# A change to a kernel

A Trainium2 kernel in Tile. Each change is traced through the code before it is run; then its result is given, and at the end why.

## The inputs

From the reference program:

~~~python
D_MODEL = 1024
BATCH = 1
SEQ = 512
DEPTH = 2
N_A_LAYERS = DEPTH // 2
N_B_LAYERS = DEPTH - N_A_LAYERS
D_SSM = D_MODEL
SSM_GROUP = 16
N_GROUPS = D_SSM // SSM_GROUP
STATE = 64
N_HEADS = 16
HEAD_DIM = 64
D_ATT = N_HEADS * HEAD_DIM
D_FF = 2816
CONV_W = 3
Q_BLOCK = 128
EPS = 1e-6
DT_MIN = 1e-3
DT_MAX = 1e-1
kernel_name = "yoco_s5_stickbreaking_convffn"
_drawn_inputs = setup_inputs
def setup_inputs(seed: int = 0) -> dict:
    key = jax.random.key(seed)
    ks = jax.random.split(key, 24)
    f32 = jnp.float32
    nrm = lambda k, shape, s: jax.random.normal(k, shape, f32) * s
    n_idx = jnp.arange(STATE, dtype=f32)
    return {
        "x": jax.random.normal(ks[0], (BATCH, SEQ, D_MODEL), f32),
        "norm_mix": 1.0 + nrm(ks[1], (DEPTH, D_MODEL), 0.02),
        "norm_ffn": 1.0 + nrm(ks[2], (DEPTH, D_MODEL), 0.02),
        "norm_kv": 1.0 + nrm(ks[3], (D_MODEL,), 0.02),
        "norm_final": 1.0 + nrm(ks[4], (D_MODEL,), 0.02),
        "ssm_w_in": nrm(ks[5], (N_A_LAYERS, D_MODEL, D_SSM), D_MODEL ** -0.5),
        "ssm_a_re": -0.5 * jnp.exp(nrm(ks[6], (N_A_LAYERS, N_GROUPS, STATE), 0.05)),
        "ssm_a_im": math.pi * n_idx + nrm(ks[7], (N_A_LAYERS, N_GROUPS, STATE), 0.01),
        "ssm_log_dt": jax.random.uniform(ks[8], (N_A_LAYERS, N_GROUPS), f32,
                                         minval=math.log(DT_MIN), maxval=math.log(DT_MAX)),
        "ssm_b_re": nrm(ks[9], (N_A_LAYERS, N_GROUPS, STATE, SSM_GROUP), (2 * SSM_GROUP) ** -0.5),
        "ssm_b_im": nrm(ks[10], (N_A_LAYERS, N_GROUPS, STATE, SSM_GROUP), (2 * SSM_GROUP) ** -0.5),
        "ssm_c_re": nrm(ks[11], (N_A_LAYERS, N_GROUPS, SSM_GROUP, STATE), (2 * STATE) ** -0.5),
        "ssm_c_im": nrm(ks[12], (N_A_LAYERS, N_GROUPS, SSM_GROUP, STATE), (2 * STATE) ** -0.5),
        "ssm_d": nrm(ks[13], (N_A_LAYERS, N_GROUPS, SSM_GROUP), 1.0),
        "ssm_w_glu": nrm(ks[14], (N_A_LAYERS, D_SSM, 2 * D_MODEL), D_SSM ** -0.5),
        "kv_w": nrm(ks[15], (D_MODEL, 2 * D_ATT), D_MODEL ** -0.5),
        "attn_w_q": nrm(ks[16], (N_B_LAYERS, D_MODEL, D_ATT), D_MODEL ** -0.5),
        "attn_w_o": nrm(ks[17], (N_B_LAYERS, D_ATT, D_MODEL), D_ATT ** -0.5),
        "ffn_w_up": nrm(ks[18], (DEPTH, D_MODEL, 2 * D_FF), D_MODEL ** -0.5),
        "ffn_conv_w": nrm(ks[19], (DEPTH, CONV_W, 1, D_FF), CONV_W ** -0.5),
        "ffn_conv_b": nrm(ks[20], (DEPTH, D_FF), 0.01),
        "ffn_w_down": nrm(ks[21], (DEPTH, D_FF, D_MODEL), D_FF ** -0.5),
    }
def setup_inputs(seed=0):
    import zlib
    import numpy as np
    out = dict(_drawn_inputs(seed))
    spreads = {}
    factors = {'norm_mix': 5.397,
     'norm_ffn': 2.792,
     'norm_kv': 5.365,
     'norm_final': 2.871,
     'ssm_a_re': 8.0,
     'ssm_b_re': 3.203,
     'ssm_b_im': 3.168,
     'ssm_c_re': 3.215,
     'ssm_c_im': 3.161,
     'ffn_conv_b': 8.0}
    for name, (base, spread) in spreads.items():
        noise = np.random.default_rng([zlib.crc32(name.encode()), seed]).standard_normal(out[name].shape)
        drawn = base * np.exp(spread * noise) if base else spread * noise
        out[name] = __import__('jax').numpy.asarray(drawn.astype(out[name].dtype))
    for name, factor in factors.items():
        out[name] = (out[name] * factor).astype(out[name].dtype)
    return out
~~~

## The kernel

This version passes the check below. Parts that the changes do not touch are left out, as marked.

~~~python
from contextlib import ExitStack
import concourse.bass as bass
import concourse.tile as tile
from concourse import mybir
from concourse._compat import with_exitstack
F32 = mybir.dt.float32
F32R = mybir.dt.float32r
I32 = mybir.dt.int32
AF = mybir.ActivationFunctionType
ALU = mybir.AluOpType
E = mybir.EngineType
MUL, ADD, SUB, MAX, MIN = ALU.mult, ALU.add, ALU.subtract, ALU.max, ALU.min
PSUM = bass.MemoryType.PSUM
DRAM = bass.MemoryType.DRAM
P = 128
S = 512
KT = 8
NH = 16
FT = 22
FF_CHUNKS = ((0, 8), (8, 15), (15, 22))
# ... lines 21 to 28 stand in the diff
SPLIT = 4
STF = 2
XD = ((0, 1), (1, 2), (2, 4), (4, 6), (6, 8))
SQS = (0, 0, 1, 1, 1, 1, 0, 4)
TAB0 = 9
TSUM = 4
SQ = 3
MAGIC = 12582912.0
NMIX0, NFFN0, NKV, NMIX1, NFFN1, NFIN = range(6)
def bc(ap, axis, shape):
    return ap.unsqueeze(axis).to_broadcast(shape)
@with_exitstack
def trunk(ctx: ExitStack, tc: tile.TileContext, A, out):
    nc = tc.nc
    V, SC, PE, GP = nc.vector, nc.scalar, nc.tensor, nc.gpsimd
    const = ctx.enter_context(tc.tile_pool(name="const", bufs=1))
    wp = ctx.enter_context(tc.tile_pool(name="wp", bufs=3))
    tp = ctx.enter_context(tc.tile_pool(name="tp", bufs=1))
    sm = ctx.enter_context(tc.tile_pool(name="sm", bufs=2))
    dr = ctx.enter_context(tc.tile_pool(name="dr", bufs=3, space=DRAM))
    cur = {}
    class Work:
        def __init__(self, name, **bufs):
            self.name, self.bufs = name, bufs
        def __enter__(self):
            self.pool = tc.tile_pool(name=self.name, bufs=1)
            cur["w"] = (self.pool.__enter__(), self.bufs)
        def __exit__(self, *a):
            self.pool.__exit__(*a)
    ps = ctx.enter_context(tc.tile_pool(name="ps", bufs=1, space=PSUM))
    used = []
    def banks_by_tag(**bufs):
        ids = sorted(range(8), key=lambda i: max([n for n, u in enumerate(used) if u == i], default=-1))
        cur["p"] = {}
        for tag, n in bufs.items():
            cur["p"][tag], ids = ids[:n], ids[n:]
    def T(name, dt=F32, tag=None):
        if tag in TP:
            return tp.tile([P, S], dt, tag=tag, name=name, bufs=TP[tag])
        pool, bufs = cur["w"]
        return pool.tile([P, S], dt, tag=tag, name=name, bufs=bufs[tag])
    def TB(name, dt=F32):
        return tp.tile([P, 2 * S], dt, tag="tb", name=name, bufs=3)
    def wide(name, n, tag):
        pool, bufs = cur["w"]
        return pool.tile([P, n * S], F32, tag=tag, name=name, bufs=bufs[tag])
    def N(name, tag, bufs):
        return sm.tile([P, S], F32, tag=tag, name=name, bufs=bufs)
    def B(name, tag="b"):
        ids = cur["p"][tag]
        ids.append(ids.pop(0))
        used.append(ids[-1])
        return ps.tile([P, S], F32, tag=f"b{ids[-1]}", name=name, bufs=1)
    def mm(o, lhsT, rhs, start, stop):
        PE.matmul(o, lhsT=lhsT, rhs=rhs, start=start, stop=stop, skip_group_check=True)
    def stt(o, a, s, b, op0, op1, eng=None):
        (eng or V).scalar_tensor_tensor(out=o, in0=a, scalar=s, in1=b, op0=op0, op1=op1)
    def tt(o, a, b, op, eng=None):
        (eng or V).tensor_tensor(out=o, in0=a, in1=b, op=op)
# ... lines 88 to 93 left out
    nc.sync.dma_start(out=par, in_=A["par"])
    cst = par[:, 0:48].rearrange("p (i k) -> p i k", i=6)
    x = const.tile([P, KT, S], F32, name="x")
    for k0, k1 in XD:
        nc.sync.dma_start(out=x[:, k0:k1], in_=A["xT"][:, k0:k1])
    ident = const.tile([P, P], F32, name="ident")
    ones = const.tile([P, P], F32, name="ones")
    GP.memset(ones, 1.0)
    def gcol(i, k):
        return cst[:, i, k:k + 1]
    def load_raw(src, cols, name="w", dma=None):
        raw = wp.tile([P, 8 * P], F32, tag="raw", name=name + "r", bufs=3)[:, :cols * P]
        (dma or nc.sync).dma_start(out=raw, in_=src)
        return raw
    def load_split(src, cols, gain=None, name="w", dma=None):
        raw = load_raw(src, cols, name, dma)
        if gain is not None:
            i, ks = gain if isinstance(gain, tuple) else (gain, slice(0, KT))
            g = cst[:, i, ks]
            n = ks.stop - ks.start
            r3 = raw.rearrange("p (k n) -> p k n", k=n)
            tt(r3, r3, bc(g, 2, [P, n, 8 * P // n]), MUL)
        return split_w(raw, cols, name)
    def split_w(raw, cols, name="w"):
        hi = split_hi(raw, cols, name)
        return hi, split_lo(raw, hi, cols, name)
    def split_hi(raw, cols, name):
        hi = wp.tile([P, 8 * P], F32R, tag="hi", name=name + "h")[:, :cols * P]
        SC.copy(out=hi, in_=raw)
        return hi
    def split_lo(raw, hi, cols, name):
        lo = wp.tile([P, 8 * P], F32R, tag="lo", name=name + "l")[:, :cols * P]
        tt(lo, raw, hi, SUB)
        return lo
    def gemm(bank, w, xs, k0=0, k1=KT, first=None, last=None):
        hi, lo = w
        for k in range(k0, min(k1, len(xs))):
            xh, xl = xs[k]
            c = slice(k * P, (k + 1) * P)
            mm(bank, hi[:, c], xh, k == 0 if first is None else first, False)
            mm(bank, hi[:, c], xl, False, False)
            mm(bank, lo[:, c], xh, False, k == k1 - 1 if last is None else last)
    def split_x(k, gain, perm=False):
        xk = x[:, k]
        if k < 5:
            h, l = T("xh", F32R, "ta"), T("xl", F32R, "ta")
        else:
            b = TB("xhl", F32R)
            h, l = b[:, 0:S], b[:, S:2 * S]
        ho, lo_ = h, l
        if perm:
            xk = xk.rearrange("p (c j) -> p j c", j=8)
            ho = h.rearrange("p (j c) -> p j c", j=8)
            lo_ = l.rearrange("p (j c) -> p j c", j=8)
        if gain is None:
            SC.copy(out=ho, in_=xk)
            tt(lo_, xk, ho, SUB)
        else:
            SC.activation(out=ho, in_=xk, func=AF.Copy, scale=gcol(gain, k))
            stt(lo_, xk, gcol(gain, k), ho, MUL, SUB)
        return h, l
    def rstd(b, stag="st"):
# ... lines 156 to 165 left out
        for n in range(3):
            q = sm.tile([P, 4], F32, name="sq2")
            tt(q, r, r, MUL)
            stt(q, q, -0.5, v, MUL, MUL)
            r2 = sm.tile([P, 4], F32, name=f"sr{n + 1}")
            stt(r2, q, 1.5, r, ADD, MUL)
            r = r2
        dg = N("dg", "sq", 1)
        dg3 = dg.rearrange("p (a c) -> p a c", c=P)
        tt(dg3, bc(ident, 1, [P, 4, P]), bc(r, 2, [P, 4, P]), MUL)
        b2 = B("rbp", stag)
        mm(b2, ones, dg, True, True)
        rb = N("rb", "rb", 1)
        SC.copy(out=rb, in_=b2)
        return rb, r
    class Stat:
        def __init__(self):
            self.acc = None
        def add(self, k):
            sq = N("sq", "sq", 1) if self.acc is not None else N("acc", "acc", 1)
            SC.activation(out=sq, in_=x[:, k], func=AF.Square)
            if self.acc is None:
                self.acc = sq
            else:
                tt(self.acc, self.acc, sq, ADD)
        def finish(self, stag="st"):
            b = B("stat", stag)
            for i in range(4):
                mm(b[:, i:i + 1], self.acc[:, i * P:(i + 1) * P], ones[:, 0:1], True, True)
            return rstd(b, stag)
    def s5(st_next):
        banks_by_tag(st=1, u=2, g=2, kb=1, v=1, y=1)
        with tc.tile_pool(name="s5", bufs=1) as sp, ExitStack() as wctx:
            def L(name, shape, bufs=None, dt=F32):
                return sp.tile([P] + shape, dt, name=name, **({"bufs": bufs} if bufs else {}))
            ldt, are, aim = par[:, 48:80], par[:, 80:112], par[:, 112:144]
            sd, eye16 = par[:, 144:152], par[:, 152:168]
            nid = L("nid", [P], dt=F32R)
            SC.preload_act_table_set("gelu_apprx_tanh_and_others")
            def halves(t):
                return t[:, 0:S], t[:, S:2 * S]
            def T16(name, tag):
                return T(name, tag=tag).rearrange("p (a h) -> p a h", h=16)
            b3, c3 = L("b3", [32, 3, 16]), L("c3", [32, 3, 16])
            def v4(t, a=4):
                return t.rearrange("p (a b) -> p a b", a=a)
            u8s, ys = [], []
# ... lines 213 to 240 stand in the diff
            w_load(2, nc.sync)
# ... lines 242 to 261 stand in the diff
                    for i in range(HALVES):
                        while len(u8s) < (0, 5, 6, 7)[i]:
                            yield
                        if k == 0:
                            accs[i] = B("gl", ("st", "u", "u", "g")[i])
                        for e in range(2):
                            w = [t[:, (2 * i + e) * P:(2 * i + e + 1) * P] for t in (his[k // 2], los[k // 2])]
                            gemm(accs[i], w, ys[k + e:], k1=1, first=k + e == 0, last=False)
                            yield
                while True:
                    yield
            raws, his, los = [], [], []
            def load(k):
                raw = wp.tile([P, 8 * P], F32, tag="raw", name="wvr", bufs=3)
                for i in range(0, HALVES, 2):
                    GP.dma_start(out=raw[:, i * 2 * P:(i + 2) * 2 * P].rearrange("p (h c) -> p h c", h=2),
                                 in_=A["w_glu"][i // 2, :, :, k * P:(k + 2) * P].rearrange("h p c -> p h c"))
                raws.append(raw)
            def prep_hi(n):
                for j in range(len(his), min(len(his) + n, 3)):
                    his.append(split_hi(raws[j], 8, "wv"))
            def prep_lo():
                for j in range(len(los), len(his)):
                    los.append(split_lo(raws[j], his[j], 8, "wv"))
            def fill(n):
                for _ in range(n):
                    next(pe)
# ... lines 289 to 295 stand in the diff
                u8 = T("u8", tag="ta")
                nc.sync.dma_start(out=u8, in_=us.rearrange("j h g c -> (j h) (g c)"))
                u8s.append(u8)
            def evac(now=True):
                while len(u8s) < (len(bus) if now else evac.ready):
                    u_out(len(u8s))
                evac.ready = len(bus)
            evac.ready = 0
            fill(PRE[0])
            bst = B("stat", "st")
            for k in range(KT - 1, SQ - 1, -1):
                tt(sqs[k - SQ], sqs[k - SQ], sqs[k], ADD)
            for k in range(SQ):
                for i in range(4):
                    mm(bst[:, i:i + 1], sqs[k][:, i * P:(i + 1) * P], ones[:, 0:1], i + k == 0, k == SQ - 1)
                fill(STF)
            small, blocks = [], []
            def s32(dt=F32):
                i = len(small)
                if i % 16 == 0:
                    blocks.append(T("small", tag=("rv", "xv", "y8")[i // 16]))
                small.append(blocks[-1][:, 32 * (i % 16):32 * (i % 16) + 32])
# ... lines 318 to 323 left out
            def exp_acc(z):
# ... lines 325 to 327 left out
                stt(r, k, -0.693359375, zc, MUL, ADD)
                stt(r, k, 2.12194440054690583e-4, r, MUL, ADD)
                cs = [1.0 / 5040, 1.0 / 720, 1.0 / 120, 1.0 / 24, 1.0 / 6, 0.5, 1.0]
                ts(p, r, cs[0])
                for c in cs[1:]:
                    stt(p, p, c, r, ADD, MUL)
# ... lines 334 to 336 left out
                stt(o, p, 1.0, e.bitcast(F32), ADD, MUL)
# ... lines 338 to 343 left out
            stt(r, k, -1.5703125, ph, MUL, ADD)
            stt(r, k, -4.837512969970703125e-4, r, MUL, ADD)
            stt(r, k, -7.54978995489188e-8, r, MUL, ADD)
# ... lines 347 to 350 left out
            for c in sc_[1:]:
                stt(sn, sn, c, r2, ADD, MUL)
            stt(sn, sn, 1.0, r, ADD, MUL)
            cc_ = [-1.0 / 3628800, 1.0 / 40320, -1.0 / 720, 1.0 / 24, -0.5]
            ts(cs_, r2, cc_[0])
            for c in cc_[1:]:
                stt(cs_, cs_, c, r2, ADD, MUL)
# ... lines 358 to 367 left out
            sq = op2(b0, sg, MUL)
            cq = op2(sg, sq, SUB)
            cosp = op2(op2(cs_, cq, MUL), op2(sn, sq, MUL), SUB)
            sinp = op2(op2(sn, cq, MUL), op2(cs_, sq, MUL), ADD)
# ... lines 372 to 376 left out
            stt(t0, den, -1.0, rden, MUL, MUL)
            stt(rden, t0, 2.0, rden, ADD, MUL)
# ... lines 379 to 381 left out
            fi = op2(op2(op2(abi, are, MUL), op2(am1, aim, MUL), SUB), rden, MUL)
            def cmul(xr, xi, yr, yi, o_r, o_i, tmp):
                ta, tb = tmp
                tt(ta, xr, yr, MUL)
                tt(tb, xi, yi, MUL)
                tt(o_r, ta, tb, SUB)
                tt(ta, xr, yi, MUL)
                tt(tb, xi, yr, MUL)
                tt(o_i, ta, tb, ADD)
# ... lines 391 to 396 left out
            pt1, pt2 = (t[:, 0:128].rearrange("p (a b) -> p a b", b=4) for t in halves(wide("pt", 3, "k")))
            for lo, n in ((2, 1), (3, 2), (5, 4)):
                b_ = lo - 1
                sh = [P, 32, n]
                cmul(pwr[:, :, 1:1 + n], pwi[:, :, 1:1 + n],
                     pwr[:, :, b_:b_ + 1].to_broadcast(sh), pwi[:, :, b_:b_ + 1].to_broadcast(sh),
                     pwr[:, :, lo:lo + n], pwi[:, :, lo:lo + n], (pt1[:, :, :n], pt2[:, :, :n]))
# ... lines 404 to 407 left out
            pt1, pt2 = (t[:, 0:256].rearrange("p (a b) -> p a b", b=8) for t in halves(wide("pt", 3, "k")))
# ... lines 409 to 411 left out
            GP.memset(bdr, 0.0)
            GP.memset(bdi, 0.0)
            for g2 in range(2):
                rows, cols = slice(64 * g2, 64 * g2 + 64), slice(g2, 32, 2)
                SC.copy(out=bdr[rows, :, cols], in_=b3[rows, :, 0])
                SC.activation(out=bdi[rows, :, cols], in_=b3[rows, :, 1], func=AF.Copy, scale=-1.0)
            for t in (b3, c3):
                tt(t[:, :, 2], t[:, :, 2], t[:, :, 0], SUB)
                stt(t[:, :, 1], t[:, :, 1], -1.0, t[:, :, 0], MUL, SUB)
            rb, _ = rstd(bst)
            fill(PRE[1])
# ... lines 423 to 430 left out
            ra, rb_ = s32(), s32()
            for i in range(8):
                er, ei = rot[:, i, 0], rot[:, i, 1]
                tt(ra, er, er, MUL)
                tt(rb_, ei, ei, MUL)
                tt(rot[:, i + 1, 0], ra, rb_, SUB)
                stt(rot[:, i + 1, 1], er, 2.0, ei, MUL, MUL)
            tb = L("tb", [2, 32, 64])
            V.memset(tb[:, 0, :, 0:1], 1.0)
            V.memset(tb[:, 1, :, 0:1], 0.0)
            sp2 = wctx.enter_context(tc.tile_pool(name="s5w", bufs=2))
            zeroed = {"kx": sp2.tile([P, 240], F32, name="kx", bufs=1), "mt": sp2.tile([P, 256], F32, name="mt", bufs=1)}
            GP.memset(zeroed["kx"][:, 0:112], 0.0)
            GP.memset(v4(zeroed["mt"])[:, :, 0:1].rearrange("p q o -> p (q o)"), 0.0)
            sh8 = [P, 4, 8, 16]
            def v5(t):
                return t.rearrange("p (a e h) -> p a e h", a=4, e=8)
            def rotations():
# ... lines 449 to 456 stand in the diff
                    tt(tb[:, 0, :, n:2 * n], q1[:, 0], q2[:, 1], SUB)
                    tt(tb[:, 1, :, n:2 * n], q1[:, 1], q2[:, 0], ADD)
                    yield
            turned = {}
            def turn_products(n):
                q = T("tq", tag="tq").rearrange("p (i r q c) -> p i r q c", i=2, r=2, q=4)
                for i in range(2):
                    for j in range(4):
                        SC.activation(out=q[:, i, :, j], in_=tb[:, :, 4 * n + j, :32], func=AF.Copy,
                                      scale=rot[:, 8, i, 4 * n + j:4 * n + j + 1])
                turned[n] = q
            def turn_sums(n):
                pr, q = slice(4 * n, 4 * n + 4), turned.pop(n)
                tt(tb[:, 0, pr, 32:64], q[:, 0, 0], q[:, 1, 1], SUB)
                tt(tb[:, 1, pr, 32:64], q[:, 0, 1], q[:, 1, 0], ADD)
            unit = {}
            def products(m3, pw3, n, e0):
                pr = slice(4 * n, 4 * n + 4)
                k3 = wide("k", 3, "k")
# ... lines 476 to 482 left out
            def op_c(n):
                k3 = products(c3, pwc3, n, 0)
                cm = TB("cm")
                sums(cm, k3)
                unit[n]["c"] = halves(cm)
            def kk(n):
                cmr, cmn = unit[n]["c"]
                bk = B("kk", "kb")
                for q in range(4):
                    o = bk[32 * q:32 * q + 32, 0:128]
                    mm(o, bdr[:, 4 * n + q], v4(cmr)[:, q], True, False)
                    mm(o, bdi[:, 4 * n + q], v4(cmn)[:, q], False, True)
                kx = zeroed["kx"]
                SC.copy(out=kx[:, 112:240], in_=bk[:, 0:128])
                unit[n]["kx"] = kx
            def kx_(n):
                kx = unit[n].pop("kx")
                stt(kx[:, 112:128], eye16, sd[:, n:n + 1], kx[:, 112:128], MUL, ADD)
# ... lines 501 to 505 left out
                mt8 = sp2.tile([P, 8, 128], F32, name="m8", bufs=1)
# ... lines 507 to 509 left out
            def op_b(n):
                unit[n] = {}
                bn = wide("bn", 2, "bn")
                unit[n]["b"] = halves(bn)
                if n < 2:
                    sums(bn, products(b3, pw3, n, 1))
                    return
                for i in range(2):
                    pr = slice(4 * n + 2 * i, 4 * n + 2 * i + 2)
                    kp = sp2.tile([P, 768], F32, name="kp", bufs=1)
                    tt(kp.rearrange("p (a e h) -> p a e h", a=6, e=8),
                       bc(b3[:, pr].rearrange("p a t h -> p (a t) h"), 2, [P, 6, 8, 16]),
                       bc(pw3[:, pr].rearrange("p a t e -> p (a t) e")[:, :, 1:9], 3, [P, 6, 8, 16]), MUL, GP)
                    k3 = kp.rearrange("p (a t c) -> p a t c", a=2, t=3)
                    o4 = bn.rearrange("p (r a c) -> p r a c", r=2, a=4)[:, :, 2 * i:2 * i + 2]
                    tt(o4, bc(k3[:, :, 0], 1, [P, 2, 2, P]), k3[:, :, 1:3].rearrange("p a t c -> p t a c"), ADD, GP)
            def bt_(n, i):
                pb = B("bt", "kb")
                for q in range(4):
                    PE.transpose(v4(pb)[:, q], v4(unit[n]["b"][i])[:, q], ident)
                bt = T("bts", tag="bt")
                SC.copy(out=bt, in_=pb)
                unit[n].setdefault("bt", []).append(bt)
            def v_(n):
                u83 = v4(u8s[n], 8)
                bts = unit[n].pop("bt")
                vb = B("v", "v")
                vb4 = vb.rearrange("p (r q c) -> p r q c", r=2, q=4)
                for ri in range(2):
                    for q in range(4):
                        for g2 in range(2):
                            mm(vb4[64 * g2:64 * g2 + 64, ri, q],
                               v4(bts[ri])[:, q, 64 * g2:64 * g2 + 64], u83[:, 2 * q + g2], True, True)
                unit[n]["v"] = vb
            def decays(n):
                m4 = v4(zeroed["mt"])
                SC.copy(out=m4[:, :, 1:64], in_=bc(mg8[:, 4 * n:4 * n + 4], 2, [P, 4, 63]))
            def states(n):
                pr = slice(4 * n, 4 * n + 4)
# ... lines 549 to 551 left out
                p = wide("p", 2, "p")
# ... lines 553 to 555 left out
                yield
                wv = T("wv", tag="wv")
                tt(wv[:, 0:256], a1[:, 0], a2[:, 1], ADD)
                tt(wv[:, 256:512], a1[:, 1], a2[:, 0], SUB)
                yield
                rv = T("rv", tag="rv")
                for ri in range(2):
                    c = slice(256 * ri, 256 * ri + 256)
                    V.tensor_tensor_scan(out=rv[:, c], data0=zeroed["mt"], data1=wv[:, c], initial=0.0, op0=MUL, op1=ADD)
                if n + 1 < KT:
                    decays(n + 1)
                yield
                p = wide("p", 2, "p")
                p1, p2 = halves(p)
                tt(p.rearrange("p (t r c) -> p t r c", t=2, r=2), bc(v4(rv, 2), 1, sh2), bc(turn, 2, sh2), MUL)
                yield
# ... lines 572 to 574 left out
                tt(xv4[:, 0, :, 1:64], r1[:, 0, :, 0:63], r2_[:, 1, :, 0:63], SUB)
                stt(xv4[:, 1, :, 1:64], r1[:, 1, :, 0:63], -1.0, r2_[:, 0, :, 0:63], MUL, SUB)
                unit[n]["x"] = xv4
            def y_in(n):
                u83 = v4(u8s[n], 8)
                mt8 = unit[n].pop("m")
                yb = B("y", "y")
                yb3 = v4(yb)
                for q in range(4):
                    for g2 in range(2):
                        mm(yb3[64 * g2:64 * g2 + 64, q], u83[:, 2 * q + g2], mt8[:, 2 * q + g2], q == 0, False)
                unit[n]["y"] = yb
            def y_state(n):
# ... lines 588 to 590 left out
                for ri, cm in enumerate(t["c"]):
                    for q in range(4):
                        for g2 in range(2):
                            rows = slice(64 * g2, 64 * g2 + 64)
                            mm(yb3[rows, q], xv4[rows, ri, q], v4(cm)[rows, q], False, ri == 1)
                y8 = T("y8", tag="y8")
                SC.activation(out=y8.rearrange("p (j q h) -> p q j h", q=4, j=8),
                              in_=yb.rearrange("p (q j h) -> p q j h", q=4, j=8), func=AF.Gelu_apprx_tanh)
                return y8
            def y_turn(y8):
                yt = B("yt", "y")
                yt3 = v4(yt, 8)
                for j in range(8):
                    for g2 in range(2):
                        rows = slice(64 * g2, 64 * g2 + 64)
                        mm(yt3[rows, j], y8[rows, 64 * j:64 * j + 64], ident[rows, rows], j == 0, False)
                yh, yl = T("yh", F32R, "ys"), T("yl", F32R, "ys")
                SC.copy(out=yh, in_=yt)
                return yt, yh, yl
            def y_low(yt, yh, yl):
                mm(yt, nid, yh, False, False)
                SC.copy(out=yl, in_=yt)
                ys.append((yh, yl))
            def run(gen, n=99):
                for _ in range(n):
                    if next(gen, True) is True:
                        return
            op_b(0)
            op_c(0)
            kk(0)
            evac()
            kx_(0)
            fill(PRE[2])
            bt_(0, 0)
            bt_(0, 1)
            table = rotations()
            run(table, TAB0)
            evac()
            v_(0)
            op_b(1)
# ... lines 631 to 636 stand in the diff
            turn_sums(0)
            turn_products(1)
            fill(PRE[4])
            evac()
            decays(0)
            zeroed["xv"] = T("xv", tag="xv")
            GP.memset(zeroed["xv"].rearrange("p (r q c) -> p r q c", r=2, q=4)[:, :, :, 0:1].rearrange("p r q o -> p (r q) o"), 0.0)
            with tc.manual_schedule(engines={E.PE, E.DVE, E.Activation}):
                for n in range(KT):
                    more = n + 2 < KT
                    if n + 1 < KT:
                        kk(n + 1)
                        v_(n + 1)
# ... lines 650 to 657 stand in the diff
                        if i == 2:
                            if n + 1 < KT:
                                kx_(n + 1)
                            prep_lo()
                        if i == TSUM and n + 1 < KT:
                            turn_sums(n + 1)
                    fill(F[n][0])
                    y8 = y_state(n)
                    evac(n == 0)
                    if more:
                        op_c(n + 2)
                    fill(F[n][1])
                    yy = y_turn(y8)
                    if more:
                        bt_(n + 2, 0)
                    fill(F[n][2])
# ... lines 674 to 679 stand in the diff
            fill(24)
            cyc = ("g", "kb", "v", "y", "st", "u", "u", "g")
            for n in range(KT):
                for i in (2 * n, 2 * n + 1):
                    src = A["w_glu"][n, i % 2]
                    if i < HALVES:
                        gemm(accs[i], load_split(src[:, 6 * P:], 2, name="wv", dma=GP), ys[6:], k1=2, first=False)
                    else:
                        accs[i] = B("gl", cyc[(i - HALVES) % 8])
                        gemm(accs[i], load_split(src, 8, name="wv", dma=GP), ys)
                bv, bg = accs[2 * n], accs[2 * n + 1]
                sg = T("sg", tag="y8")
                SC.activation(out=sg, in_=bg, func=AF.Sigmoid)
                tt(sg, bv, sg, MUL)
                xn = x[:, n].rearrange("p (c j) -> p j c", j=8)
                tt(xn, xn, sg.rearrange("p (j c) -> p j c", j=8), ADD)
                st_next(n)
    def ffn(layer, prev, st_next):
        with Work(f"ff{layer}", a=24, g=2, acc=2, s=2, u=3, y=8, half=10):
            banks_by_tag(b=7, st=1)
            rb, _ = prev.st.finish()
            ffn_body(layer, prev.xs, rb, st_next)
    def ffn_body(layer, xs, rb, st_next):
        cw = const.tile([P, FT, 4], F32, name="cw")
        nc.scalar.dma_start(out=cw, in_=A["conv"][layer])
        for ci, (f0, f1) in enumerate(FF_CHUNKS):
            acts = []
            for f in range(f0, f1):
                wg = load_split(A["w_up"][layer, f, 0], 8, name="wg")
                bg = B("fg")
                gemm(bg, wg, xs)
                wu = load_split(A["w_up"][layer, f, 1], 8, name="wu")
                bu = B("fu")
                gemm(bu, wu, xs)
                g = T("g", tag="g")
                tt(g, bg, rb, MUL)
                acc = T("acc", tag="acc")
                SC.activation(out=acc, in_=g, func=AF.Identity, scale=cw[:, f, 2:3], bias=cw[:, f, 3:4])
                stt(acc[:, 1:], g[:, :S - 1], cw[:, f, 1:2], acc[:, 1:], MUL, ADD)
                stt(acc[:, 2:], g[:, :S - 2], cw[:, f, 0:1], acc[:, 2:], MUL, ADD)
                s = T("s", tag="s")
                SC.activation(out=s, in_=acc, func=AF.Silu)
                u = T("u", tag="u")
                tt(u, bu, rb, MUL)
                tt(u, u, s, MUL)
                ah, al = T("ah", F32R, "a"), T("al", F32R, "a")
                SC.copy(out=ah, in_=u)
                tt(al, u, ah, SUB)
                acts.append((ah, al))
            for n in range(KT):
                w = load_split(A["w_dn"][layer, n][:, f0 * P:f1 * P], f1 - f0, name="wd")
                if f1 == FT and n == KT - 1 and hasattr(st_next, "last"):
                    st_next.last(w, acts)
                    return
                bd = B("fd")
                gemm(bd, w, acts)
# ... lines 736 to 738 left out
    def attention(prev, st_next):
        with Work("att", aw=9, tw=4, os=16, o=2, kq=8, kv=2):
            banks_by_tag(z=6, d0=1, d1=1)
            rb, rtok = prev.st.finish("d0")
            with tc.tile_pool(name="at", bufs=1) as ap:
                attention_body(ap, prev.xs, rb, rtok, st_next)
    def attention_body(ap, xs, rb, rtok, st_next):
        consts = {}
        def load_consts():
            for n, wd in (("ntri", P), ("nones", P), ("ident", P), ("mask", P)):
                raw = T("cr", tag="kv")
                nc.scalar.dma_start(out=raw[:, 0:wd], in_=A[n][:, 0:wd])
                consts[n] = t = ap.tile([P, wd], F32R, name="c" + n)
                V.tensor_copy(out=t, in_=raw[:, 0:wd])
        def W2(name, wd, dt=F32R):
            tag = "aw" if dt == F32R else "tw"
            if wd == S:
                return T(name, dt, tag)
            return ap.tile([P, wd], dt, tag=tag + "m", name=name, bufs=5 if dt == F32R else 2)
        class Weight:
            def __init__(self, src, cols, gain=None):
                self.src, self.cols, self.g = src, cols, gain
            def load(self):
                if callable(self.src):
                    self.raw = wp.tile([P, 8 * P], F32, tag="raw", name="awr", bufs=3)
                    self.src(self.raw)
                else:
                    self.raw = load_raw(self.src, self.cols, "aw")
            def gain(self):
                if self.g:
                    g = cst[:, self.g[0], self.g[1]]
                    n = self.g[1].stop - self.g[1].start
                    r3 = self.raw.rearrange("p (k n) -> p k n", k=n)
                    tt(r3, r3, bc(g, 2, [P, n, 8 * P // n]), MUL)
            def hi(self):
                self.h = split_hi(self.raw, self.cols, "aw")
            def lo(self):
                self.w = self.h, split_lo(self.raw, self.h, self.cols, "aw")
        class Proj:
            halves = 2
            def __init__(self, nm, pair, gain, sc):
                self.ws = [Weight(A[nm][pair], 8, (gain, slice(0, KT)))]
                self.pair, self.sc, self.keys = pair, sc, nm == "w_k"
            def step(self, half, tag):
                if half == 0:
                    self.b = B("kqb", tag)
                gemm(self.b, self.ws[0].w, xs, k0=4 * half, k1=4 * half + 4, **edge(half))
            def take(self):
                self.t = T("kq", tag="kv")
                stt(self.t, self.b, self.sc, rb, MUL, MUL)
            def top(self):
                self.a, self.d = T("kqa", F32R, "kq"), T("kqb", F32R, "kq")
                SC.copy(out=self.a[:64], in_=self.t[:64])
                SC.copy(out=self.d[64:], in_=self.t[64:])
            def rest(self):
# ... lines 794 to 798 left out
                for l, t, h in zip(low, (self.t[:64], self.t[64:]), (self.a[:64], self.d[64:])):
                    tt(l, t, h, SUB)
                kq.setdefault(self.pair, []).append((self.a, self.d, self.l))
            def place(self):
                if self.keys:
                    SC.copy(out=self.a[64:], in_=self.a[:64])
                    SC.copy(out=self.d[:64], in_=self.d[64:])
        class Vals:
            def __init__(self, quad, part):
                self.quad, self.part = quad, part
                self.ws = [Weight(A["w_v"][quad, i], 8, (NKV, slice(4 * i, 4 * i + 4))) for i in range(2)] if part == 0 else []
                if part == 0:
                    vws[quad] = self.ws
            def step(self, half, tag):
                ws = [w.w for w in vws[self.quad]]
                if half == 0:
                    self.b = B("v", tag)
                    if self.part == 0:
                        vvs[self.quad] = ap.tile([P, 4, 4, P], F32R, tag="vv", name="vv", bufs=2)
                i = 2 * self.part + half
                c = slice(i * P, i * P + P)
                o = self.b[:, 256 * half:256 * half + 256]
                for k, (xh, xl) in enumerate(xs):
                    wh, wl = (t.rearrange("p (k n) -> p k n", n=256)[:, k % 4] for t in ws[k // 4])
                    mm(o, xh[:, c], wh, half == 0 and k == 0, False)
                    mm(o, xh[:, c], wl, False, False)
                    mm(o, xl[:, c], wh, False, k == KT - 1)
            def take(self):
                p2 = slice(2 * self.part, 2 * self.part + 2)
                self.t = T("vt", tag="kv")
# ... lines 829 to 834 left out
            def top(self):
                for src, h, _ in self.parts:
                    SC.copy(out=h, in_=src)
            def rest(self):
                for src, h, l in self.parts:
                    tt(l, src, h, SUB)
            def place(self):
                pass
        class Out:
            def __init__(self, n, ends, w=None, at=0):
                self.n, self.ends, self.at = n, ends, at
                self.w = w or Weight(A["w_o"][n][:, ends[0] * P:ends[-1] * P], ends[-1] - ends[0])
                self.ws = [] if w else [self.w]
            def step(self, i, tag):
                if i == 0:
                    self.b = B("ob", tag)
                k0, k1 = self.ends[i:i + 2]
                w = [t[:, (self.at + k0 - self.ends[0]) * P:] for t in self.w.w]
                gemm(self.b, w, osp[k0:], k1=k1 - k0, **edge(i))
# ... lines 854 to 861 left out
        def edge(half):
            return {"first": False} if half else {}
        kq, vvs, vws = {}, {}, {}
        lows = []
        for i in range(2):
            pair = [ap.tile([P, S], F32R, name=f"kl{i}{e}") for e in range(2)]
            for e, t in enumerate(pair):
                GP.memset(t[64 - 64 * e:128 - 64 * e].bitcast(F32), 0.0)
            lows.append(pair)
# ... lines 871 to 873 left out
        class Head:
            def __init__(self, i):
                self.i, self.pair, self.e = i, i // 2, i % 2
                self.rows = slice(64 * self.e, 64 * self.e + 64)
                if self.e == 0:
                    os_.append(T("o", tag="o"))
# ... lines 880 to 883 left out
            def scores(self):
                keys, queries = kq[self.pair]
                kd, kl, qs = keys[self.e], keys[2][self.e], queries[self.e]
                self.z = [B(f"z{i}", "z") for i in range(3)]
                for kb in (3, 1, 2, 0):
                    o = self.at(kb)
                    kc = slice(kb * P, kb * P + P)
                    q = slice(kb * P, S)
                    mm(o, kd[:, kc], qs[:, q], kb != 1, False)
                    mm(o, kl[:, kc], qs[:, q], False, False)
                    if kb == 1:
                        mm(self.z[0][:, 0:2 * P].rearrange("p (b q) -> p b q", b=2), consts["ident"],
                           bc(consts["mask"], 1, [P, 2, P]), False, False)
                    elif kb != 3:
                        mm(o[:, 0:P], consts["ident"], consts["mask"], False, False)
            def log_terms(self, between=None):
                self.L = [(W2("lh", wd), W2("ll", wd)) for wd, _ in banks]
                self.t = ts_ = [W2("t", wd, F32) for wd, _ in banks]
                acts = [dict(out=t, in_=z[:, :wd], func=AF.Abs) for t, z, (wd, _) in zip(ts_, self.z, banks)]
                acts += [dict(out=t, in_=t, func=AF.Exp, scale=-1.0) for t in ts_]
                acts += [dict(out=t, in_=t, func=AF.Ln, bias=1.0) for t in ts_]
                with tc.issue_after(lnexp.ins):
                    for i, act in enumerate(acts):
                        if between and i == TURN:
                            between()
                        SC.activation(**act)
            def softplus(self, between=None):
                for s in range(5):
                    if between and s == JOIN:
                        between()
                    if s < 3:
                        t = self.t[s]
                        stt(t, self.z[s][:, :banks[s][0]], 0.0, t, MAX, ADD)
# ... lines 917 to 919 left out
                    if s > 1:
                        lh, ll = self.L[s - 2]
                        tt(ll, self.t[s - 2], lh, SUB)
            def cumulate(self):
                for i, (wd, kbs) in enumerate(banks):
                    for l in self.L[i]:
                        mm(self.z[i][:, :wd], consts["ntri"], l, False, False)
# ... lines 927 to 944 left out
            def values(self):
                self.ob = ob = B("ob", f"d{1 - self.e}")
                first = True
                for i, (wd, kbs) in enumerate(banks):
                    for kb in kbs[::-1]:
                        c0 = place[kb][1]
                        for wx in self.w[i]:
                            mm(ob[:, kb * P:S], vvs[self.pair // 2][:, kb, 2 * (self.pair % 2) + self.e],
                               wx[:, c0:c0 + width[kb]], first, kb == 0)
                            first = False
# ... lines 955 to 982 left out
        last = Out(5, (0, 7, 8))
# ... lines 984 to 1156 left out
    class Final:
# ... lines 1158 to 1165 left out
        def last(self, w, acts):
            n, H = KT - 1, S // 2
            halves = [slice(0, H), slice(H, S)]
            bs = [B("fd")[:, 0:H] for _ in halves]
            sq, v, r, q, rr = ([T(t, tag="half")[:, 0:H] for _ in halves] for t in ("sq7", "v7", "r7", "q7", "rr7"))
# ... lines 1171 to 1178 left out
            def chain(i, steps):
                c = halves[i]
                for s, f in enumerate((
# ... lines 1182 to 1184 left out
                        lambda: SC.activation(out=r[i], in_=total[:, c], func=AF.Abs_reciprocal_sqrt,
                                              scale=1.0 / 1024.0, bias=self.eps),
# ... lines 1187 to 1276 left out
~~~

## The check

Each version is built for the chip and then run in the instruction-level simulator with its race detector on. The run must end, and the outputs must be finite and agree with the reference within bounds. A version can fail by a data race, a semaphore race, a deadlock, NaN or inf, wrong values, a read of memory that it has not written, or a refusal by the build. The simulator fills memory that was never written with NaN and refuses most reads of bytes that still belong to an earlier tile. Tile gives a tile its slot at its first write; tiles of one tag take their slots in the order in which the code first writes them, while other ready work may be reordered; a deadlock over slots is found when the kernel is built.

## Change 1, to the kernel above

~~~diff
--- before.py
+++ after.py
@@ -21,8 +21,8 @@
 EPS = 1e-6
 AW = 22
 TP = {"ta": 10}
-PRE = (11, 12, 10, 5, 3)
-F = ((4, 0, 3, 0), (1, 1, 1, 1), (2, 1, 1, 0), (3, 1, 1, 3), (3, 2, 1, 1), (1, 1, 1, 0), (1, 2, 2, 3), (0, 0, 3, 3))
+PRE = (11, 14, 14, 9, 10)
+F = ((0, 0, 0, 0),) * 2 + ((1, 1, 1, 1),) * 6
 HALVES = 4
 X = (2, 1, 0)
 TURN, JOIN = 7, 1
@@ -213,28 +213,38 @@
             xs, sqs, bus = [], [], []
             def gained():
                 k = len(xs)
-                xg = T("xg", tag="ys")
-                SC.activation(out=xg.rearrange("p (j c) -> p j c", j=8),
-                              in_=x[:, k].rearrange("p (c j) -> p j c", j=8)[:, ::-1], func=AF.Copy,
-                              scale=gcol(NMIX0, k))
-                xs.append(xg)
+                xg, h, l = T("xg", tag="ta"), T("xgh", F32R, "ys"), T("xgl", F32R, "ys")
+                SC.activation(out=xg, in_=x[:, k], func=AF.Copy, scale=gcol(NMIX0, k))
+                SC.copy(out=h, in_=xg)
+                tt(l, xg, h, SUB, GP)
+                xs.append((h, l))
+            sq_tiles = [T("sqb", tag="bt") for _ in range(2)] + [T("sqw", tag=t) for t in ("wv", "tq")]
+            for t in ("p", "bn"):
+                sq_tiles += halves(wide("sq2", 2, t))
             def square():
                 k = len(sqs)
-                t = T("sq", tag="ys")
+                t = sq_tiles[k]
                 SC.activation(out=t, in_=x[:, k], func=AF.Square)
                 sqs.append(t)
+            wis, accs = [], {}
+            tags = ("u", "u", "g", "g")
+            def w_load(n, q):
+                raw = wp.tile([P, 8 * P], F32, tag="raw", name="wi", bufs=3)
+                hi = wp.tile([P, 8 * P], F32R, tag="hi", name="wih")
+                lo = wp.tile([P, 8 * P], F32R, tag="lo", name="wil")
+                for c in ((slice(0, 256), slice(256, 1024)) if n == 0 else (slice(0, 1024),)):
+                    q.dma_start(out=raw[:, c], in_=A["w_in"][n][:, c])
+                    if n == 0:
+                        SC.copy(out=hi[:, c], in_=raw[:, c])
+                    else:
+                        GP.tensor_copy(out=hi[:, c], in_=raw[:, c])
+                    tt(lo[:, c], raw[:, c], hi[:, c], SUB, GP)
+                wis.append((hi, lo))
+            w_load(0, GP)
             for k in range(KT):
                 gained()
                 for _ in range(SQS[k]):
                     square()
-            wis, accs = [], {}
-            tags = ("u", "u", "g", "g")
-            def w_load(n, q):
-                raw = wp.tile([P, 8 * P], F32, tag="raw", name="wi", bufs=3)
-                for c in ((slice(0, 256), slice(256, 1024)) if n == 0 else (slice(0, 1024),)):
-                    q.dma_start(out=raw[:, c], in_=A["w_in"][n][:, c])
-                wis.append(raw)
-            w_load(0, GP)
             w_load(1, nc.sync)
             for t, n in ((b3, "b3"), (c3, "c3")):
                 nc.sync.dma_start(out=t, in_=A[n])
@@ -242,20 +252,21 @@
             nc.sync.dma_start(out=ident, in_=A["ident"])
             SC.activation(out=nid, in_=ident, func=AF.Copy, scale=-1.0)
             def steps():
-                for n in range(KT):
-                    if n > 2:
-                        w_load(n, GP)
+                for ns in ((0, 1), (2,), (3,), (4,), (5,), (6,), (7,)):
+                    for n in ns:
+                        if n > 2:
+                            w_load(n, GP)
                     if n == KT - 1:
                         for k in (0, 2, 4):
                             load(k)
                     while len(u8s) < n - 3:
                         yield
-                    bu = B("u", tags[n % 4])
+                    bank = {n: B("u", tags[n % 4]) for n in ns}
                     for k in range(KT):
-                        mm(bu, wis[n][:, k * P:k * P + P], xs[k], k == 0, k == KT - 1)
-                        if k == KT - 1:
-                            bus.append(bu)
-                        yield
+                        for n in ns:
+                            gemm(bank[n], [t[:, k * P:] for t in wis[n]], xs[k:], k1=1, first=k == 0, last=k == KT - 1)
+                            yield
+                    bus.extend(bank.values())
                 for k in range(0, KT - 2, 2):
                     while len(los) <= k // 2 or len(ys) < k + 2:
                         yield
@@ -289,7 +300,7 @@
             pe = steps()
             def u_out(n):
                 u = T("u", tag="ta")
-                tt(u.rearrange("p (j c) -> p j c", j=8), bus[n].rearrange("p (j c) -> p j c", j=8),
+                tt(u.rearrange("p (j c) -> p j c", j=8), bus[n].rearrange("p (c j) -> p j c", j=8)[:, ::-1],
                    rb.rearrange("p (c j) -> p j c", j=8)[:, ::-1], MUL)
                 us = dr.tile([8, 16, 8, 64], F32, tag="us", name="us")
                 nc.sync.dma_start(out=us.rearrange("j h g c -> (h g) j c"), in_=u.rearrange("p (j c) -> p j c", j=8))
@@ -449,8 +460,8 @@
                 for lv in range(5):
                     n = 1 << lv
                     sh = [P, 2, 32, n]
-                    q1, q2 = (wp.tile([P, 8 * P], F32, tag=t, name="tq")[:, :64 * n]
-                              .rearrange("p (r q c) -> p r q c", r=2, q=32) for t in ("hi", "lo"))
+                    q1, q2 = (t[:, :64 * n].rearrange("p (r q c) -> p r q c", r=2, q=32)
+                              for t in (wide("tp", 2, "p"), TB("tp")))
                     for q_, e_ in ((q1, rot[:, 3 + lv, 0]), (q2, rot[:, 3 + lv, 1])):
                         tt(q_, tb[:, :, :, :n], e_.unsqueeze(1).unsqueeze(3).to_broadcast(sh), MUL)
                     yield
@@ -631,6 +642,7 @@
             fill(PRE[3])
             bt_(1, 0)
             bt_(1, 1)
+            op_b(2)
             op_c(1)
             run(table)
             turn_products(0)
@@ -650,8 +662,6 @@
                     if n and n + 1 < KT:
                         turn_products(n + 1)
                     y_in(n)
-                    if more:
-                        op_b(n + 2)
                     st = states(n)
                     for i in range(5):
                         run(st, 1)
@@ -674,6 +684,8 @@
                     y_low(*yy)
                     if more:
                         bt_(n + 2, 1)
+                    if n + 3 < KT:
+                        op_b(n + 3)
                     fill(F[n][3])
                     if n:
                         prep_hi(1)
~~~

### Trace

1. Hunks in order.
- `PRE` and `F` alter how many generator yields are traced at each place.
- `gained`: `xg` moves to tag "ta" in natural time order; `h`, `l` (F32R) take "ys"; one GpSimd subtract is added.
- `sq_tiles`: squares move from "ys" to "bt", "wv", "tq", "p", "bn".
- `w_load`: adds `hi`/`lo` tiles in `wp`, moves before the gains; `wis` holds pairs.
- `steps`: weights 0 and 1 are interleaved in two "u" banks, with `gemm` replacing the fp32 `mm`; `bus.extend` comes after the loop.
- `u_out`: reads the bank as `(c j)`, reversed.
- `rotations`: temporaries move from "hi"/"lo" to wide "p" and `TB`.
- `op_b(2)` goes before the loop, `op_b(n + 3)` at the end of each trip.

2. Is time order kept? Before, the bank column was (j c) with j reversed by the activation. Now column c*8+j holds time c*8+j, and `bus[n].rearrange("p (c j) -> p j c", j=8)[:, ::-1]` gives position (j, c) the time c*8+7-j. The `rb` operand uses the identical view, and `u` stays "(j c)". The two match. The instruction has one PSUM input and one SBUF input, so the one-PSUM-tensor limit holds.

3. `gemm(bank[n], [t[:, k * P:] for t in wis[n]], xs[k:], k1=1, ...)`: the inner range is 0 to 1, column slice 0:P of a view beginning at k*P, activation `xs[k]`. The start flag is set only on the first of three matmuls at k=0. Groups 0 and 1 are open together, in which banks? Two `B("u", "u")` calls rotate two ids, a then b, so they differ. The Trainium skill's PSUM page limits the clearing by `first_mm` to one bank, so group 1 does not disturb group 0. The product drops only lo*lo.

4. Yields. Group (0,1) has 16; n=2 has 17..24, n=3 25..32, n=4 33..40, n=5 41..48, n=6 49..56, n=7 57..64. `bus` grows only on the resume after a group.
- `fill(11)` then 3 x `STF` 2: 17 yields, `bus` = 2.
- `fill(PRE[1]=14)`: 31, `bus` = 3. `evac()` makes `u8s` = 3.
- `fill(14)`: 45; at 33 n=4 needs `len(u8s)` at least 1 (3), at 41 n=5 needs 2 (3). `bus` = 5, `evac()` gives 5.
- `fill(9)`: 54; n=6 needs 3. `bus` = 6.
- `fill(10)`: 64; n=7 needs 4 (5). `bus` = 7, `evac()` gives 7.
No yield is lost, and all projection matmuls precede the manual loop.

5. Bank reuse: n=4 takes a (bus 0), n=5 takes b (bus 1), n=6 takes c (bus 2), n=7 takes d (bus 3). `u_out(0..2)` precede yield 33; `u_out(3)` is traced before yield 57. Each earlier reader is traced before its overwriter.

6. Does the late `bus.extend` starve `u8s[7]`? Trips 0 and 1 have no fills; `evac` leaves 7. In trip 2 the first fill resumes, `bus` = 8, and `evac(False)` sets `ready` to 8. Trip 3 performs `u_out(7)`. Its first reader is `v_(7)` in trip 6. Closed.

7. Gate of the GLU part. `load(0)`, `load(2)`, `load(4)` ran at yield 57, so `raws` has 3. `prep_hi(1)` in trips 1, 2, 3 indexes raws 0, 1, 2. `prep_lo` in trips 2, 3, 4 makes `los` 1, 2, 3. Trip 2's first fill needs `los` > 0 and `ys` >= 2: both hold. `accs[0]` takes "st"; `accs[1]` takes a, evacuated as bus 4; in trip 3 `accs[2]` takes b, evacuated as bus 5, and `accs[3]` takes c, evacuated as bus 6. Trip 4 needs `los` > 1 and `ys` >= 4 (4 stand); trip 6 needs `los` > 2 and `ys` >= 6 (6 stand). Six trips of 4 fills are 24 yields, exactly 3 x 4 x 2. The final `fill(24)` idles.

8. Slots of "hi"/"lo", three each, under the loop's fixed order of PE, DVE and Activation. Weights 0, 1, 2 fill them; `w_load(3)` is traced at yield 25, after all readers of 0, 1, 2. `w_load(7)` needs weight 4 done, at yield 40. `his[0]` needs weight 5's slot, `his[2]` weight 7's; their matmuls end at yield 64, before the loop. No fixed-order write waits for a later matmul. Raw tiles of weights are released by GpSimd/Activation reads traced before `load` needs the slots.

9. "ys": `h` and `l` for eight k are 16 tiles, live to yield 64. The count of slots is in left-out lines, but `yh`/`yl` of eight groups all remain live for the final `gemm(..., ys)`, which also needs 16. `yh` of trip 0 waits only for pre-loop matmuls. "ta" with 10 slots: `xg` leaves after `h` and `l` are formed; later eight `u8` and one passing `u` are 9. Closed.

10. `sq_tiles`: 2 + 1 + 1 + 2 + 2 = 8, and `SQS` sums to 8, so the last index is 7. Halves of a wide tile are 0:512 and 512:1024, disjoint. Could "bt" have a single slot? `bt_(0, 0)` and `bt_(0, 1)` both live until `v_(0)`, so it has two. The sums fold 7 into 4, 6 into 3, 5 into 2, 4 into 1, 3 into 0; matmuls read 0..2. The sums and the matmuls together need only the squares, `ones` and the "st" bank, so the next users of the tags, such as the first `bn` and the first rotation `p`, have something that ends to wait for. Left-out lines may use the tags for temporaries, but these come after the squares in code order.

11. Rotation scratch: n = 16 at most, 64*16 = 1024 columns, the width of `wide(.., 2, "p")` and of `TB`. `run(table, 9)` stops with level 4's products written and unsummed; `op_c(1)` then takes a `TB`. Live: `cm` 0, level 4's tile, `cm` 1, which is three of three. `run(table)` releases one. `op_c(2)` in trip 0 takes it, `op_c(3)` takes `cm` 0's after `y_state(0)`. Does anything between want "p"? `op_b(1)`, `op_b(2)` and `op_c(1)` use "bn", "k" and `kp`. No cycle.

12. `op_b` order: 0, 1, 2, then trips 0..4 give 3..7. `unit[n+2]` exists before `op_c(n + 2)`. `bn` 2 follows both transposes of `bn` 1, `bn` 3 follows `bt_(2, 1)`. The only fixed-order reader of `bn` n+2 is `bt_(n + 2, ...)`, whose producer on GpSimd is traced a trip earlier.

13. Legality and neighbours on GpSimd: new operands `raw`, `hi`, `lo`, `xg`, `h`, `l` are all SBUF, so the PSUM ban is not met. Could another Q7 core's stale bytes be read between the new `GP.tensor_copy` and the subtract? The Trainium skill's GPSIMD page warns only where a different core's partitions are read; both instructions use the same partitions one to one, and Tile adds waits. F32R output of a GpSimd op is new in the printed lines; it is a 4-byte type, and the Trainium skill does not say it is refused. This remains a small doubt. No pool gains a larger tile or a new tag, so space does not grow.

14. Weighing: the riskiest access is the fixed-order write of `his` and `yh` into slots held by projection operands; the count of exactly 64 yields before the loop closes it. The next is the three `TB` slots, closed by `run(table)` before the loop. What remains is GpSimd's rounding to F32R and the left-out slot counts. The forecast is a pass.

Verdict before the run: it passes the check (chance of passing: 84 in 100).

### Result

The version passed the check.

## Why change 1 passed

A near version was refused by the build:

~~~text
ValueError: I-111: Engine Pool is invalid for TensorScalarPtr instruction. Must be DVE. A scalar_tensor_tensor runs only on the Vector engine (DVE), and the compiler refuses the program. Use nc.vector.scalar_tensor_tensor
  line 1223, in trunk: s5(nx)
  line 246, in s5: gained()
  line 220, in gained: stt(l3, xk, gcol(NMIX0, k), h3, MUL, SUB, GP)
  line 85, in stt: (eng or V).scalar_tensor_tensor(out=o, in0=a, scalar=s, in1=b, op0=op0, op1=op1)
~~~

From that version to this one (the hunks that bear on the fault; 6 others are left out):

~~~diff
--- before.py
+++ after.py
@@ -214,9 +214,8 @@
             def gained():
                 k = len(xs)
-                xk = x[:, k].rearrange("p (c j) -> p j c", j=8)[:, ::-1]
-                h, l = T("xgh", F32R, "ys"), T("xgl", F32R, "ys")
-                h3, l3 = (t.rearrange("p (j c) -> p j c", j=8) for t in (h, l))
-                SC.activation(out=h3, in_=xk, func=AF.Copy, scale=gcol(NMIX0, k))
-                stt(l3, xk, gcol(NMIX0, k), h3, MUL, SUB, GP)
+                xg, h, l = T("xg", tag="ta"), T("xgh", F32R, "ys"), T("xgl", F32R, "ys")
+                SC.activation(out=xg, in_=x[:, k], func=AF.Copy, scale=gcol(NMIX0, k))
+                SC.copy(out=h, in_=xg)
+                tt(l, xg, h, SUB, GP)
                 xs.append((h, l))
             sq_tiles = [T("sqb", tag="bt") for _ in range(2)] + [T("sqw", tag=t) for t in ("wv", "tq")]
@@ -301,5 +301,5 @@
             def u_out(n):
                 u = T("u", tag="ta")
-                tt(u.rearrange("p (j c) -> p j c", j=8), bus[n].rearrange("p (j c) -> p j c", j=8),
+                tt(u.rearrange("p (j c) -> p j c", j=8), bus[n].rearrange("p (c j) -> p j c", j=8)[:, ::-1],
                    rb.rearrange("p (c j) -> p j c", j=8)[:, ::-1], MUL)
                 us = dr.tile([8, 16, 8, 64], F32, tag="us", name="us")
~~~

The change puts the residual of each gained input on Pool, and the opcode is where this could most easily break. The near version wrote `stt(l3, xk, gcol(NMIX0, k), h3, MUL, SUB, GP)`, which multiplies by the per-partition gain and subtracts in one instruction. The message names the rule: `scalar_tensor_tensor` runs only on the Vector engine, and the build refuses it on Pool. The rule comes from the message, not from a skill page.

This version first stores the gained value with `SC.activation(out=xg, in_=x[:, k], func=AF.Copy, scale=gcol(NMIX0, k))`, and then needs only `tt(l, xg, h, SUB, GP)` on Pool. That is a plain tensor_tensor, a form the starting kernel already gives to `GP` in `op_b`. The pass shows the build takes it with an F32R output. The starting kernel had no such residual: its fp32 `mm` read `xs[k]` directly.

The near version also reversed and regrouped the columns while writing `h3`. Here `xg` keeps time order, so `u_out` reads the bank through `rearrange("p (c j) -> p j c", j=8)[:, ::-1]`, the same view as its `rb` operand. Column c*8+j is thus taken once, at the right place.

The trace in hindsight. The forecast was right. The recounts hold: 17, 31, 45, 54 and 64 yields before the loop; 8 squares; three `TB` tiles when `run(table)` resumes; 24 yields for three pairs of `ys`. Step 2 settled the order of columns. Step 13 came nearest to the build rule, but it tested memories and the F32R type and did not ask which opcode Pool accepts; its doubt over an F32R output from GpSimd is settled for the build and the simulator, not for a chip. Step 9 rested on the left-out slot count of "ys", and step 10 on left-out users of the borrowed tags. The pass is consistent with both.

To carry over. When elementwise work moves to Pool, check each opcode as well as each operand's memory: here a fused `scalar_tensor_tensor` was refused, while a scaled copy on the Scalar engine followed by a Pool tensor_tensor was built. If the split also changes column order, follow the view to the reader.
